# A change to a kernel

A Trainium2 kernel in Tile. Each change is traced through the code before it is run; then its result is given, and at the end why.

## The inputs

From the reference program:

~~~python
D_MODEL = 2048
BATCH = 1
SEQ = 1024
DEPTH = 1
D_MIX = D_MODEL
RET_HEAD_DIM = 128
RET_HEADS = (D_MIX // 2) // RET_HEAD_DIM
RET_WIDTH = RET_HEADS * RET_HEAD_DIM
RET_CHUNK = 128
RET_THETA = 10000.0
RET_DECAY_BASE = 5
GN_EPS = 1e-5
ATT_HEAD_DIM = 128
ATT_HEADS = (D_MIX - RET_WIDTH) // ATT_HEAD_DIM
ATT_KV_HEADS = 2
ATT_WIDTH = ATT_HEADS * ATT_HEAD_DIM
ATT_KV_WIDTH = ATT_KV_HEADS * ATT_HEAD_DIM
WINDOW = 128
ATT_BLOCK = 128
ROPE_THETA = 500000.0
ROPE_DIMS = ATT_HEAD_DIM // 4
NORM_EPS = 1e-6
MASK_VALUE = -1e30
D_IN_PROJ = 4 * RET_WIDTH + 2 * ATT_WIDTH + 2 * ATT_KV_WIDTH
kernel_name = "hybrid_retention_window_gqa_block"
_drawn_inputs = setup_inputs
def setup_inputs(seed: int = 0) -> dict:
    key = jax.random.key(seed)
    ks = jax.random.split(key, 10)
    x = jax.random.normal(ks[0], (BATCH, SEQ, D_MODEL), jnp.float32)
    w_in = jax.random.normal(ks[1], (DEPTH, D_MODEL, D_IN_PROJ), jnp.float32) * (D_MODEL ** -0.5)
    w_out = jax.random.normal(ks[2], (DEPTH, D_MIX, D_MODEL), jnp.float32) * (D_MIX ** -0.5)
    norm_w = 1.0 + 0.01 * jax.random.normal(ks[3], (DEPTH, D_MODEL), jnp.float32)
    exps = RET_DECAY_BASE + jnp.arange(RET_HEADS, dtype=jnp.float32)
    base_logit = jnp.log(2.0 ** exps - 1.0)
    decay_fwd = base_logit[None] + 0.01 * jax.random.normal(ks[4], (DEPTH, RET_HEADS), jnp.float32)
    decay_bwd = base_logit[None] + 0.01 * jax.random.normal(ks[5], (DEPTH, RET_HEADS), jnp.float32)
    gn_w = 1.0 + 0.01 * jax.random.normal(ks[6], (DEPTH, RET_WIDTH), jnp.float32)
    gn_b = 0.01 * jax.random.normal(ks[7], (DEPTH, RET_WIDTH), jnp.float32)
    sink = jax.random.normal(ks[8], (DEPTH, ATT_HEADS), jnp.float32)
    final_norm_w = 1.0 + 0.01 * jax.random.normal(ks[9], (D_MODEL,), jnp.float32)
    return {"x": x, "w_in": w_in, "w_out": w_out, "norm_w": norm_w,
            "decay_fwd": decay_fwd, "decay_bwd": decay_bwd, "gn_w": gn_w, "gn_b": gn_b,
            "sink": sink, "final_norm_w": final_norm_w}
def setup_inputs(seed=0):
    import zlib
    import numpy as np
    out = dict(_drawn_inputs(seed))
    spreads = {}
    factors = {'norm_w': 7.269, 'gn_w': 8.0, 'gn_b': 8.0, 'sink': 8.0, 'final_norm_w': 5.569}
    for name, (base, spread) in spreads.items():
        noise = np.random.default_rng([zlib.crc32(name.encode()), seed]).standard_normal(out[name].shape)
        drawn = base * np.exp(spread * noise) if base else spread * noise
        out[name] = __import__('jax').numpy.asarray(drawn.astype(out[name].dtype))
    for name, factor in factors.items():
        out[name] = (out[name] * factor).astype(out[name].dtype)
    return out
~~~

## The kernel

This version passes the check below. Parts that the changes do not touch are left out, as marked.

~~~python
from collections import deque
from contextlib import ExitStack
import concourse.bass as bass
import concourse.tile as tile
from concourse import mybir
from concourse.masks import make_identity
from concourse._compat import with_exitstack
F32 = mybir.dt.float32
F32R = mybir.dt.float32r
BF16 = mybir.dt.bfloat16
AF = mybir.ActivationFunctionType
ALU = mybir.AluOpType
AX = mybir.AxisListType
PSUM = bass.MemoryType.PSUM
DRAM = bass.MemoryType.DRAM
P = 128
S = 1024
D = 2048
KT = D // P
NT = S // P
HALF = 512
RH = 8
AH = 8
KVH = 2
GN_EPS = 1e-5
NORM_EPS = 1e-6
SCALE = float(P) ** -0.5
M = 4
PRODUCTS = (1, 2, 6, 5, 7, 3, 4)
ON_X = (1, 6, 7, 4)
BLOCKS = {
# ... lines 32 to 34 left out
T_RQ, T_RK, T_RV, T_RG, T_AQ, T_AK, T_AV, T_AG = 0, 8, 16, 24, 32, 40, 42, 44
EARLY = ("akv", "aq0", "aq1", "rk0", "rq0")
LATE = ("rv0", "rk1", "rq1", "rv1")
GATES = ("ag0", "ag1", "rg0", "rg1")
PHASES = ((0, EARLY), (1, EARLY + LATE), (0, LATE + GATES), (1, GATES))
AHEAD = 2
ORDERED = {getattr(mybir.EngineType, n) for n in ("PE", "SP", "Pool", "Activation", "DVE")}
# ... lines 42 to 48 left out
):
    nc = tc.nc
    x, w_in, w_out, out = x[0], w_in[0], w_out[0], out[0]
    const = ctx.enter_context(tc.tile_pool(name="const", bufs=1))
    dram = ctx.enter_context(tc.tile_pool(name="dram", bufs=1, space=DRAM))
    psp = ctx.enter_context(tc.tile_pool(name="psp", bufs=4, space=PSUM))
    def right(name):
        return tc.tile_pool(name=name, bufs=1, reuse_waits="tile", side="right")
    def pj():
        return psp.tile([P, HALF], F32, name="pj", tag="pj", bufs=4)
    def ax():
        return psp.tile([P, HALF], F32, name="ax", tag="ax", bufs=4)
    def low(dst, src, high):
        nc.vector.tensor_tensor(out=dst, in0=src, in1=high.bitcast(F32), op=ALU.subtract)
    def split(dst_h, dst_l, src):
        nc.scalar.copy(out=dst_h, in_=src)
        low(dst_l, src, dst_h)
    def add(dst, a, b):
        nc.vector.tensor_tensor(out=dst, in0=a, in1=b, op=ALU.add)
    def sub(dst, a, b):
        return nc.vector.tensor_tensor(out=dst, in0=a, in1=b, op=ALU.subtract)
    def mm3(po, aH, aL, bH, bL, first=True, last=True, **kw):
        nc.tensor.matmul(po, aH, bH, start=first, stop=False, **kw)
        nc.tensor.matmul(po, aH, bL, start=False, stop=False, **kw)
        nc.tensor.matmul(po, aL, bH, start=False, stop=last, **kw)
    def behind(it, ins):
        if it:
            tc.keep_in_program_order(ins)
    def blk(i, n=1):
        return slice(i * P, (i + n) * P)
    def half(i):
        return slice(i * HALF, (i + 1) * HALF)
    def chunks(t):
        return t.rearrange("p (c e) -> p c e", e=P)
    ctx.enter_context(tc.manual_schedule(engines={mybir.EngineType.PE, mybir.EngineType.SP, mybir.EngineType.Pool}))
    jobs = []
    def start(job):
        if next(job, True) is None:
            jobs.append(job)
    def tick():
        jobs[:] = [j for j in jobs if next(j, True) is None]
    def idle(n):
        for _ in range(n):
            yield
    def together(*parts):
        parts = list(parts)
        while parts:
            parts = [p for p in parts if next(p, True) is None]
            yield
    pr = [dram.tile([P, S], F32, name=f"pr{i}") for i in range(52)]
    mix = [dram.tile([P, S], F32, name=f"mix{i}") for i in range(KT)]
    kept = [{i: dram.tile([P, 2, M, HALF], F32R, name=f"kept{k}_{i}") for i in PRODUCTS} for k in range(2)]
    ident = const.tile([P, P], F32, name="ident")
    make_identity(nc, ident)
    vec_t = const.tile([P, KT + 2 * RH], F32, name="vec_t")
    nw, gw, gb = vec_t[:, 0:KT], vec_t[:, KT:KT + RH], vec_t[:, KT + RH:]
    rms = const.tile([P, NT], F32, name="rms")
    neg_half = const.tile([P, NT], F32, name="neg_half")
    nc.vector.memset(neg_half, -0.5)
    combp = ctx.enter_context(tc.tile_pool(name="comb", bufs=1))
    wp = ctx.enter_context(tc.tile_pool(name="wp", bufs=1))
    w_v = w_in.rearrange("(k p) c -> p k c", p=P)
    def comb_tile(i):
        return combp.tile([P, 2, M, HALF], F32R, name=f"c{i}", tag=f"c{i}")
    def ct():
        return wp.tile([P, HALF], F32, name="ct", tag="ct", bufs=8)
    def operand(src, k0=0, k1=M):
        wH, wL = (wp.tile([P, M, 2 * P], F32R, name=n, tag=n, bufs=AHEAD) for n in ("wH", "wL"))
        split(wH[:, k0:k1], wL[:, k0:k1], src[:, k0:k1])
        return wH, wL
    def quarter(part, b, n, k):
        t = wp.tile([P, M, 2 * P], F32, name=f"a{n}{k}", tag=f"a{n}{k}")
        k0, c0 = (2 * part + k - 1) * M, BLOCKS[b] + 2 * P * (n - 1)
        nc.sync.dma_start(out=t, in_=w_v[:, k0:k0 + M, c0:c0 + 2 * P])
        return t
    QUARTERS = ((1, 1), (1, 2), (2, 1), (2, 2))
    units = [(part, b) for part, blocks in PHASES for b in blocks]
    w_next = {}
    def operands():
        for u in range(len(units)):
            a = dict(w_next)
            if u == 0:
                for (n, k), last in zip(QUARTERS + QUARTERS[:2], (False, False, True, True, True, True)):
                    if (n, k, last) == (1, 1, False):
                        op = operand(a[n, k], 0, 2)
                        yield
                        split(*(t[:, 2:4] for t in op), a[n, k][:, 2:4])
                        yield op
                        continue
                    op = operand(a[n, k])
                    if last:
                        w_next[n, k] = quarter(*units[1], n, k)
                    yield op
                continue
            def then(n, k):
                if u + 1 < len(units):
                    w_next[n, k] = quarter(*units[u + 1], n, k)
                else:
                    place_free(n, k)
            a11, a12, a21, a22 = (a[q] for q in QUARTERS)
            yield operand(a11)
            op = operand(a12)
            s2 = wp.tile([P, M, 2 * P], F32, name="s2", tag="s2")
            behind(clock[0] >= 33, sub(a11, a11, a21))
            sub(s2, a22, a11)
            yield op
            yield operand(s2)
            add(a21, a21, a22)
            op = operand(a21)
            then(2, 1)
            yield op
            op = operand(a11)
            sub(s2, a12, s2)
            then(1, 1)
            if u + 1 < len(units):
                then(1, 2)
            yield op
            op = operand(s2)
            if u + 1 == len(units):
                then(1, 2)
            yield op
            op = operand(a22)
            then(2, 2)
            yield op
    def combine(b11, b12, b21, b22, tmp, sink):
        t = {1: b11, 2: b21, 7: b12, 3: b22}
        def sums():
            t1, t2 = tmp(), tmp()
            sub(t1, b12, b11)
            sub(t2, b22, t1)
            t.update({5: t1, 6: t2, 4: t2})
        def put(i):
            if i == 7:
                sub(b12, b22, b12)
            if i == 4:
                sub(t[4], b21, t[4])
            split(*sink(i), t[i])
        return sums, put
    done, seen = set(), set()
    comb = {}
    stores = []
    def flush():
        for first, dst, t in stores:
            if first:
                nc.sync.dma_start(out=dst, in_=t)
            else:
                nc.gpsimd.dma_start(out=dst, in_=t, accum_op=ALU.add)
        stores.clear()
    def evict(b, i, a, bank, held):
        def store(n, m, t):
            stores.append((b not in seen, pr[BLOCKS[b] // P + 2 * n + a][:, half(m)], t))
        if i in (1, 6, 5, 4):
            t = ct()
            nc.scalar.copy(out=t, in_=bank)
            if i == 4:
                store(1, 0, t)
            else:
                held[i, a] = t
        else:
            t = held.pop(({2: 1, 7: 5, 3: 6}[i], a))
            add(t, bank, t)
            store(*{2: (0, 0), 7: (1, 1), 3: (0, 1)}[i], t)
    ops, ready = operands(), deque()
    unscaled = []
    def prepare():
        if (op := next(ops, None)) is not None:
            ready.append(op)
    def first_block(b, of):
        ops_, t = {}, 0
        for m, order in ((0, QUARTERS), (1, QUARTERS[2:] + QUARTERS[:2])):
            for n, k in order:
                if k == 1:
                    banks = [pj(), pj()]
                if t not in (3, 4):
                    prepare()
                if t not in (4, 5):
                    ops_[n, k] = ready.popleft()
                wH, wL = ops_[n, k]
                for q in range(M):
                    if q == M - 1:
                        flush()
                    for a in range(2):
                        cH, cL = of[k, m]
                        mm3(banks[a], wH[:, q, blk(a)], wL[:, q, blk(a)], cH[:, q], cL[:, q], k == 1 and q == 0, k == 2 and q == M - 1)
                        if k == 2 and q == M - 1:
                            e = ct()
                            nc.scalar.copy(out=e, in_=banks[a])
                            (unscaled if m == 0 else stores).append((True, pr[BLOCKS[b] // P + 2 * (n - 1) + a][:, half(m)], e))
                    advance()
                t += 1
        seen.add(b)
        on_done(0, b)
    def project(on_done, on_free):
        for p, (part, blocks) in enumerate(PHASES):
            for b in blocks:
                if b == blocks[0] and p == 0:
                    first_block(b, quarters)
                    continue
                X, Y = [pj(), pj()], [pj(), pj()]
                held = {}
                for i in PRODUCTS:
                    prepare()
                    wH, wL = ready.popleft()
                    bank, c = (X if i in ON_X else Y), comb[i]
                    for k in range(M):
                        if k == M - 1:
                            flush()
                        for a in range(2):
                            w = blk(a)
                            mm3(bank[a], wH[:, k, w], wL[:, k, w], c[:, 0, k], c[:, 1, k],
                                k == 0 and i in (1, 2, 5), k == M - 1, skip_group_check=True)
                            if k == M - 1:
                                evict(b, i, a, bank[a], held)
# ... lines 262 to 269 left out
    PART = D // 2
    stp_ = ExitStack()
    st = stp_.enter_context(right("st"))
    src0 = st.tile([P, 2, M, S], F32, name="src", tag="src")
    xh = {}
    xs = {}
    for i, of in ((7, [(t, 0) for t in range(4)]), (5, [(t, 1) for t in range(4)]), (6, [(4, 0), (4, 1), (5, 0), (5, 1)]),
                  (4, [(6, 0), (6, 1), (7, 0), (7, 1)])):
        xs[i] = combp.tile([P, 4, PART], F32, name="xt", tag=f"c{i}")
        xh.update({of[j]: xs[i][:, j] for j in range(4)})
    junk = combp.tile([P, 2, PART], BF16, name="junk", tag="c3")
    def load_x(q, t):
        q.dma_start(out=xh[t, 0][:, half(0)], in_=x[blk(t), half(0)])
    def load_xs(dst, t, n, c):
        nc.sync.dma_start(out=dst, in_=x[blk(t, n), c].rearrange("(t p) c -> p t c", p=P))
    ssx = st.tile([P, 3, NT], F32, name="ssx")
    def squares(t, i, act, q=None):
        c, to = slice(0, PART) if q is None else half(q), 2 if i == 1 else q or 0
        if act:
            nc.scalar.activation(out=junk[:, 0, c], in_=xh[t, i][:, c], func=AF.Square, accum_out=ssx[:, to, t:t + 1])
        else:
            nc.vector.tensor_tensor_reduce(out=junk[:, 1, c], in0=xh[t, i][:, c], in1=xh[t, i][:, c], scale=1.0, scalar=0.0,
                                           op0=ALU.mult, op1=ALU.add, accum_out=ssx[:, to, t:t + 1])
    def factors_of(a, b):
        rs, ss = rms[:, a:b], ssx[:, :, a:b]
        if a < 4:
            add(ss[:, 0], ss[:, 0], ss[:, 1])
        nc.vector.scalar_tensor_tensor(out=rs, in0=ss[:, 0], scalar=D * NORM_EPS, in1=ss[:, 2], op0=ALU.add, op1=ALU.add)
        nc.gpsimd.tensor_tensor(out=rs, in0=rs, in1=neg_half[:, a:b], op=ALU.pow)
    def scale_x(t):
        if t == NT - 1:
            nc.scalar.activation(out=xh[t, 0], in_=xh[t, 0], func=AF.Copy, scale=rms[:, t:t + 1])
        else:
            nc.vector.tensor_scalar(out=xh[t, 0], in0=xh[t, 0], scalar1=rms[:, t:t + 1], scalar2=None, op0=ALU.mult)
    def turn(dst, parts, k):
        pt = ax()
        for i, part in enumerate(parts):
            nc.tensor.transpose(pt[:, blk(i)], part, ident)
        nc.scalar.activation(out=dst, in_=pt, func=AF.Copy, scale=nw[:, k:k + 1])
    def turn_x(m, k):
        turn(src0[:, k // M, k % M, half(m)], [xh[4 * m + i, 0][:, blk(k)] for i in range(4)], k)
    def keep(part):
        for i in PRODUCTS:
            for hl in range(2):
                assert held_part[i] == part
                nc.sync.dma_start(out=kept[part][i][:, hl].bitcast(F32), in_=comb[i][:, hl].bitcast(F32))
                yield from idle(6 if part == 0 else 12)
        kept_parts.add(part)
    held_part, kept_parts = {}, set()
    parts = [[], []]
    def parts_of(part, src):
        parts[part] += [combine(*(src[:, s, 2 * j:2 * j + 2, half(m)] for s in range(2) for m in range(2)),
                                lambda: st.tile([P, 2, HALF], F32, name="tt", bufs=4),
                                lambda i, j=j: tuple(comb[i][:, hl, 2 * j:2 * j + 2] for hl in range(2))) for j in range(2)]
    def hold(i, part):
        comb[i] = comb_tile(i)
        held_part[i] = part
    def second_part():
        x2 = x[:, PART:].rearrange("s (h c) -> s h c", h=2)
        src = None
        for j in range(2):
            for m in range(2):
                xp = []
                for t in range(4 * m, 4 * m + 4):
                    xp.append(st.tile([P, 2, 2 * P], F32, name="xp", bufs=4))
                    nc.sync.dma_start(out=xp[-1], in_=x2[blk(t), :, 2 * P * j:2 * P * (j + 1)])
                yield from idle(10)
                for i in range(4):
                    nc.vector.tensor_scalar(out=xp[i], in0=xp[i], scalar1=rms[:, 4 * m + i:4 * m + i + 1], scalar2=None, op0=ALU.mult)
                yield from idle(3)
                if src is None:
                    src = st.tile([P, 2, M, S], F32, name="src", tag="src")
                for s in range(2):
                    for i in range(2):
                        turn(src[:, s, 2 * j + i, half(m)], [xp[t][:, s, blk(i)] for t in range(4)], (2 + s) * M + 2 * j + i)
                        yield
        parts_of(1, src)
        for sums, _ in parts[1]:
            yield from idle(4)
            sums()
    vec = st.tile([KT, P], F32, name="vec")
    all_manual = ExitStack()
    all_manual.enter_context(tc.manual_schedule(engines=ORDERED))
    a11 = w_next[1, 1] = wp.tile([P, M, 2 * P], F32, name="a11", tag="a11")
    def half_of_a11(k0):
        c0 = BLOCKS[units[0][1]]
        nc.sync.dma_start(out=a11[:, k0:k0 + 2], in_=w_v[:, k0:k0 + 2, c0:c0 + 2 * P])
    load_x(nc.sync, 0)
    nc.scalar.dma_start(out=vec, in_=norm_w[0].rearrange("(k p) -> k p", p=P))
    half_of_a11(0)
    load_x(nc.scalar, 1)
    load_x(nc.sync, 2)
    load_x(nc.scalar, 3)
    half_of_a11(2)
    load_xs(xs[7][:, :, half(1)], 0, 4, half(1))
    w_next[1, 2] = quarter(*units[0], 1, 2)
    def load_row(t):
        nc.sync.dma_start(out=xs[6 if t < 6 else 4][:, t % 2 * 2:t % 2 * 2 + 2].rearrange("p a b -> p (a b)"), in_=x[blk(t)])
    load_row(4)
    w_next[2, 1] = quarter(*units[0], 2, 1)
    load_row(5)
    w_next[2, 2] = quarter(*units[0], 2, 2)
    load_row(6)
    load_row(7)
    for t in (0, 2):
        load_xs(xs[5][:, t:t + 2], t, 2, slice(PART, D))
    def rotate(pool, table, sets):
        for m in range(2):
            cs = [pool.tile([P, HALF], F32, name=f"rt{k}") for k in range(2)]
            for k in range(2):
                nc.sync.dma_start(out=cs[k], in_=table[:, k, half(m)])
            for of in sets:
                ts = [pool.tile([P, HALF], F32, name=f"rx{k}") for k in range(2)]
                for t, runs in zip(ts, of):
                    n = runs[0][2]
                    for i, (c, r, _) in enumerate(runs):
                        nc.sync.dma_start(out=t[i * n:(i + 1) * n], in_=pr[c][r:r + n, half(m)])
                yield from idle(5)
                n = of[0][0][2]
                u = slice(0, n * len(of[0]))
                for t, f in zip(ts, cs):
                    behind(True, nc.vector.tensor_tensor(out=t[u], in0=t[u], in1=f[u], op=ALU.mult))
                yield
                add(ts[0][u], ts[0][u], ts[1][u])
                yield from idle(2)
                for i, (c, r, _) in enumerate(of[0]):
                    nc.sync.dma_start(out=pr[c][r:r + n, half(m)], in_=ts[0][i * n:(i + 1) * n])
                yield
    def rotate_att(pool, *sets):
        return rotate(pool, rot_a, [([(c, 0, 32) for c in tiles], [(c, r, 16) for c in tiles for r in (16, 0)]) for tiles in sets])
    def transposed(src):
        for b in range(2):
            pt = ax()
            for t in range(4):
                nc.tensor.transpose(pt[:, blk(t)], src[:, blk(b * 4 + t)], ident)
            yield b, pt
    clock = [0]
    since = {}
    finished = set()
    def needs(*blocks):
        while not all(b in done for b in blocks):
            yield
        while clock[0] < max(since[b] for b in blocks) + 8:
            yield
    def attention():
        with right("att") as att:
            bnd = att.tile([P, 3 * P], F32, name="bnd")
            nc.sync.dma_start(out=bnd, in_=band)
            snk = att.tile([P, AH], F32, name="snk")
            nc.sync.dma_start(out=snk, in_=sink.to_broadcast([P, AH]))
            kv = {}
            def fetch(n, c):
                kv[n] = att.tile([P, S], F32, name="ld", bufs=2)
                nc.sync.dma_start(out=kv[n], in_=pr[c])
            def take_k():
                kv["k"] = kH, kL = [att.tile([P, S], F32R, name="k" + c) for c in "HL"]
                split(kH, kL, kv["ldk"])
            def take_v():
                kv["v"] = vH, vL = [att.tile([P, NT, P], F32R, name="v" + c) for c in "HL"]
                for b, pt in transposed(kv["ldv"]):
                    split(vH[:, 4 * b:4 * b + 4], vL[:, 4 * b:4 * b + 4], chunks(pt))
                    yield
            def heads(i):
                q = att.tile([P, 2, S], F32, name="q")
                for h in range(2):
                    nc.sync.dma_start(out=q[:, h], in_=pr[T_AQ + i + h])
                (kH, kL), (vH, vL) = kv["k"], kv["v"]
                st = {}
                def window(n):
                    return max(n - 1, 0), min(n + 2, NT)
                def queries(n):
                    st["q", n] = qH, qL = [att.tile([P, 2, P], F32R, name="qb" + c, bufs=2) for c in "HL"]
                    split(qH, qL, q[:, :, blk(n)])
                def scores(n):
                    lo, hi = window(n)
                    w = (hi - lo) * P
                    moff = (lo - n + 1) * P
                    qH, qL = st.pop(("q", n))
                    for h in range(2):
                        sp = ax()
                        mm3(sp[:, 0:w], qH[:, h], qL[:, h], kH[:, lo * P:hi * P], kL[:, lo * P:hi * P])
                        st["s", n, h] = s = att.tile([P, 3 * P + 1], F32, name="s", bufs=4)
                        sink_h = snk[:, i + h:i + h + 1]
                        nm = att.tile([P, 1], F32, name="nm", bufs=4)
# ... lines 454 to 457 left out
                        den = att.tile([P, 1], F32, name="den", bufs=4)
                        nc.scalar.activation(out=s[:, 0:w + 1], in_=s[:, 0:w + 1], func=AF.Exp, scale=-1.0, bias=nm, accum_out=den)
                        nc.vector.reciprocal(out=den, in_=den)
                        nc.vector.tensor_scalar(out=s[:, 0:w], in0=s[:, 0:w], scalar1=den, scalar2=None, op0=ALU.mult)
                def turn(n):
                    lo, hi = window(n)
                    st["p", n] = pH, pL = [att.tile([P, 3, 2, P], F32R, name="p" + c) for c in "HL"]
                    for h in range(2):
                        s, pt = st.pop(("s", n, h)), ax()
                        for j in range(hi - lo):
                            nc.tensor.transpose(pt[:, blk(j)], s[:, blk(j)], ident)
                        split(pH[:, 0:hi - lo, h], pL[:, 0:hi - lo, h], chunks(pt[:, 0:(hi - lo) * P]))
                def values(n):
                    lo, hi = window(n)
                    pH, pL = st.pop(("p", n))
                    if n % 2 == 0:
                        st["po"] = ax()
                    po = st["po"].rearrange("p (n h e) -> p n h e", n=2, h=2)
                    for j in range(hi - lo):
                        mm3(po[:, n % 2], vH[:, lo + j], vL[:, lo + j], pH[:, j], pL[:, j], j == 0, j == hi - lo - 1)
                    if n % 2 == 1:
                        nc.scalar.copy(out=q[:, :, blk(n - 1, 2)].rearrange("p h (n e) -> p n h e", n=2), in_=po)
                    if n % 4 == 3:
                        for h in range(2):
# ... lines 482 to 506 left out
            def later():
                yield from needs("aq1")
                yield from rotate_att(att, range(T_AQ + 4, T_AQ + 8))
# ... lines 510 to 522 left out
    lg, qd, kd, cd = (const.tile([P, H2], F32, name=n) for n in ("lg", "qd", "kd", "cd"))
    def decays():
        passing = wp.tile([P, 4 * H2 + 5 + P], F32, name="passing", tag="ct", bufs=8)
        dec, au, az, aq = (passing[:, i * H2:(i + 1) * H2] for i in range(4))
        stp, gn = passing[:, 4 * H2:4 * H2 + 5], passing[0:H2, 4 * H2 + 5:]
        for r0, of in ((0, gn_w), (RH, gn_b)):
# ... lines 529 to 535 left out
        nc.scalar.copy(out=vec_t[:, KT:], in_=pt[:, 0:H2])
# ... lines 537 to 559 left out
    def retention():
        with right("ret") as ret:
            df = ret.tile([P, P], F32, name="df")
            db = ret.tile([P, P], F32, name="db")
# ... lines 564 to 567 left out
            rot = ret.tile([P, 2, S], F32, name="rot")
            HP = P // 2
            def fetch(name, c, h):
                t = ret.tile([P, S], F32, name=name, tag=name)
                nc.sync.dma_start(out=t, in_=pr[c + h])
                beside = []
                def pair(i):
                    beside.append(ret.tile([P, HALF], F32, name="rx", tag="sd" if h == 0 and c == T_RQ else "rx", bufs=2))
                    for r in (0, HP):
                        nc.sync.dma_start(out=beside[i][r:r + HP], in_=pr[c + h][HP - r:P - r, half(i)])
# ... lines 578 to 588 left out
            def fetch_v(h):
                yield from needs("rv" + str(h // 4))
                t = ret.tile([P, S], F32, name="vT", tag="vdq")
                nc.sync.dma_start(out=t, in_=pr[T_RV + h])
                yield from idle(5)
                vs[h] = t
            def next_of(name, c, h):
                if h < RH:
                    yield from idle(2)
                    yield from needs(("rk" if c == T_RK else "rq") + str(h // 4))
                    yield from fetch(name, c, h)
            def head(h):
                dT = ret.tile([P, P], F32, name="dT", tag="dT")
# ... lines 602 to 610 left out
                for b in range(2):
# ... lines 612 to 616 left out
                    sd = ret.tile([P, 4, P], F32, name="sd", tag="sd", bufs=2)
# ... lines 618 to 622 left out
                v = ret.tile([P, NT, P], F32, name="v_tok")
# ... lines 624 to 628 left out
                k_tok = ret.tile([P, NT, P], F32, name="k_tok", tag="y")
# ... lines 630 to 633 left out
                vd = ret.tile([P, NT, 2, P], F32, name="vd", tag="vdq")
# ... lines 635 to 637 left out
                sH, sL = (ret.tile([P, 2 * NT - 2, P], F32R, name="s" + c) for c in "HL")
                prev = None
                def outer(i0):
                    kvp = ax()
                    todo = []
                    for i in range(i0, min(i0 + 2, NT - 1)):
                        for d in range(2):
                            c, to = (NT - 1 - i, NT - 2 - i) if d else (i, i + 1)
                            p = kvp[:, blk(len(todo))]
                            nc.tensor.matmul(p, k_tok[:, c], vd[:, c, d], start=True, stop=True)
                            todo.append((i, d, to, p))
                    return todo
                ahead = outer(0)
                yield
                for i0 in range(2, NT + 2, 2):
                    todo, ahead = ahead, (outer(i0) if i0 < NT else None)
                    for i, d, to, p in todo:
                        if d == 0:
                            cur = ret.tile([P, 2, P], F32, name="st", bufs=2)
                        if i == 0:
                            nc.vector.tensor_copy(out=cur[:, d], in_=p)
                        else:
                            nc.vector.scalar_tensor_tensor(out=cur[:, d], in0=prev[:, d], scalar=cd[:, d * RH + h:d * RH + h + 1],
                                                           in1=p, op0=ALU.mult, op1=ALU.add)
                        split(sH[:, 2 * to + d - 1], sL[:, 2 * to + d - 1], cur[:, d])
                        if d == 1:
                            prev = cur
                    yield
                qhl = ret.tile([P, 2, S], F32R, name="qhl", tag="vdq")
                qH, qL = qhl[:, 0], qhl[:, 1]
                split(qH, qL, qT)
                start(next_of("qT", T_RQ, h + 1))
                y = ret.tile([P, NT, P], F32, name="y", tag="y")
                bn = ret.tile([P, NT, 6], F32, name="bn")
                mv = ret.tile([P, NT, 2], F32, name="mv")
                yield from idle(2)
                def cross(c0):
                    cr = ax().rearrange("p (c d e) -> p c d e", d=2, e=P)
                    for t in range(2):
                        c = c0 + t
                        lo, hi = (1 if c == 0 else 0), (1 if c == NT - 1 else 2)
                        mm3(cr[:, t, lo:hi], qH[:, blk(c)], qL[:, blk(c)], *(s[:, 2 * c + lo - 1:2 * c + hi - 1] for s in (sH, sL)))
                    yield
                    for d in range(2):
# ... lines 682 to 687 left out
                def inner(b):
                    yi = ax()
                    for t in range(4):
                        nc.tensor.matmul(yi[:, blk(t)], sds[b][:, t], v[:, 4 * b + t], start=True, stop=True)
                    nc.scalar.copy(out=y[:, 4 * b:4 * b + 4], in_=chunks(yi))
                    yield
                yield from inner(0)
# ... lines 695 to 701 left out
            def normed(h, y, bn, mv):
# ... lines 703 to 707 left out
                rs = ret.tile([P, NT], F32, name="rstd")
                nc.vector.tensor_scalar(out=rs, in0=mv[:, :, 1], scalar1=GN_EPS, scalar2=None, op0=ALU.add)
                nc.gpsimd.tensor_tensor(out=rs, in0=rs, in1=neg_half, op=ALU.pow)
                yield from idle(2)
# ... lines 712 to 724 left out
                yield
                for dst, yo in outs:
                    nc.sync.dma_start(out=dst, in_=yo)
                finished.add(h)
            def heads():
# ... lines 730 to 744 left out
    def advance():
        clock[0] += 1
        if clock[0] == 33:
            all_manual.close()
        tick()
    parts_of(0, src0)
    quarters = {}
    def turn_and_split(s, k, t):
        turn_x(1, s * M + k)
        split(t[:, 0, k], t[:, 1, k], src0[:, s, k, half(1)])
    def rounded(s, k, pt):
        nc.scalar.activation(out=comb[s + 1][:, 0, k], in_=pt, func=AF.Copy, scale=nw[:, s * M + k:s * M + k + 1])
    def left_over(s, k, pt):
        t = comb[s + 1]
        nc.vector.scalar_tensor_tensor(out=t[:, 1, k], in0=pt, scalar=nw[:, s * M + k:s * M + k + 1], in1=t[:, 0, k].bitcast(F32),
                                       op0=ALU.mult, op1=ALU.subtract)
    def keep_bank(s, k, pt):
        to, w = src0[:, s, k, half(0)], nw[:, s * M + k:s * M + k + 1]
        if k % 2:
            nc.scalar.activation(out=to, in_=pt, func=AF.Copy, scale=w)
        else:
            nc.vector.tensor_scalar(out=to, in0=pt, scalar1=w, scalar2=None, op0=ALU.mult)
    def rest_of_first():
        yield
        for k in range(M):
            yield
            pt = ax()
            for t in range(4):
                nc.tensor.transpose(pt[:, blk(t)], xh[t, 0][:, blk(M + k)], ident)
            for read in (rounded, keep_bank, left_over) if k % 2 else (rounded, left_over, keep_bank):
                read(1, k, pt)
            squares(k, 0, k % 2 == 0, 1)
    def sums_of_x():
        ready = {8: (4, 6), 11: (6, 8), 17: (0, 4)}
        both = {5: 4, 7: 5, 8: 6, 10: 7}
        second = {13: 0, 14: 1, 15: 2, 16: 3}
        scaled = {9: (4,), 11: (5,), 12: (6, 7)}
        for n in range(1, 18):
            yield
            if n in ready:
                factors_of(*ready[n])
            if n in both:
                squares(both[n], 0, True)
                squares(both[n], 1, False)
            for t in scaled.get(n, ()):
                scale_x(t)
            if n in second:
                squares(second[n], 1, n < 15)
    def scale_first():
        factors, rows = ct(), ct()
        nc.vector.tensor_copy(out=chunks(factors), in_=rms[:, 0:4].rearrange("p (t o) -> p t o", o=1).broadcast_to([P, 4, P]))
        yield from idle(2)
        pt = ax()
        for t in range(4):
            nc.tensor.transpose(pt[:, blk(t)], factors[:, blk(t)], ident)
        nc.scalar.copy(out=rows, in_=pt)
        yield
        def scale(t):
            nc.vector.tensor_tensor(out=t, in0=t, in1=rows, op=ALU.mult)
        for s in range(2):
            for k in range(M):
                scale(src0[:, s, k, half(0)])
                if k % 2:
                    yield
        yield from idle(31 - clock[0])
        for first, dst, e in unscaled:
            scale(e)
            stores.append((first, dst, e))
            yield
    def rest_of_x():
        yield from idle(15)
        b12 = combp.tile([P, 2, M, HALF], F32R, name="b12", tag="c7")
        for s in range(2):
            if s == 1:
                hold(3, 0)
            t = comb[3] if s else b12
            quarters[s + 1, 1] = t[:, 0], t[:, 1]
            for k in range(M):
                turn_and_split(s, k, t)
                if (s, k) == (0, 3):
                    start(scale_first())
                yield
        yield from idle(23 - clock[0])
        for i in (1, 2):
            for _, put in parts[0]:
                put(i)
                yield
        yield from idle(31 - clock[0])
        for sums, _ in parts[0]:
            sums()
            yield
        for i in (6, 5, 7, 4):
            hold(i, 0)
            yield from idle({6: 31, 5: 37, 7: 42, 4: 48}[i] - clock[0])
            for _, put in parts[0]:
                put(i)
                yield
        start(keep(0))
        start(second_part())
        yield from idle(60)
        start(decays())
    pts = [ax() for k in range(M)]
    idling = pj()
    def turn_ident(n):
        for _ in range(n):
            nc.tensor.matmul(idling[:, 0:P], ident, ident, start=True, stop=True)
    for i in (1, 2):
        hold(i, 0)
        quarters[i, 0] = comb[i][:, 0], comb[i][:, 1]
    turn_ident(8)
    for t in range(4):
        for k in range(M):
            nc.tensor.transpose(pts[k][:, blk(t)], xh[t, 0][:, blk(k)], ident)
        if t == 0:
            squares(t, 0, True, 0)
            pv = pj()
            nc.tensor.transpose(pv[:, 0:KT], vec, ident[0:KT, 0:KT])
            nc.scalar.copy(out=vec_t[:, 0:KT], in_=pv[:, 0:KT])
            nc.vector.tensor_scalar(out=nw, in0=nw, scalar1=D ** 0.5, scalar2=None, op0=ALU.mult)
        if t == 1:
            squares(t, 0, False, 0)
            prepare()
        turn_ident(2)
    for k in range(M):
        rounded(0, k, pts[k])
        left_over(0, k, pts[k])
        if k == 1:
            prepare()
    for k in range(M):
        keep_bank(0, k, pts[k])
    for t in (2, 3):
        squares(t, 0, t == 2, 0)
    for job in (rest_of_first(), rest_of_x(), sums_of_x()):
        start(job)
    to_load = deque()
    def reload(part):
        yield
        while to_load:
            i = to_load.popleft()
            for hl in range(2):
                nc.sync.dma_start(out=comb[i][:, hl].bitcast(F32), in_=kept[part][i][:, hl].bitcast(F32))
                yield from idle(3)
# ... lines 887 to 904 left out
    def on_done(p, b):
        if b in done:
            since.setdefault(b, clock[0])
        if p == 1 and b == "akv":
            start(attention())
        if p == 2 and b == "rq1":
            start(residual())
    GROUPS = D // HALF
    OUT = ((0, 0), (0, 1), (1, 0), (1, 1))
    res = [dram.tile([P, D], F32, name=f"res{t}") for t in range(NT)]
# ... lines 915 to 919 left out
    def residual():
        for t in range(NT):
            nc.sync.dma_start(out=res[t], in_=x[blk(t)])
            yield from idle(12)
    PLACES = {(1, 1): (("wp", "a21"), ("wp", "a11")), (1, 2): (("wo", "r0"), ("wo", "r1")),
              (2, 1): (("wp", "a12"), ("wp", "s2")), (2, 2): (("wp", "a22"), ("wo", "r2"))}
    wo_next = {q: [None, None] for q in QUARTERS}
    def half_quarter(u, n, k, j, place):
        part, pair = OUT[u]
        pool, tag = place[j]
        t = pools[pool].tile([P, 2, HALF], F32, name=tag, tag=tag)
        k0 = (RH if part == 0 else 0) + (k - 1) * M + 2 * j
        nc.sync.dma_start(out=t, in_=wo_v[:, k0:k0 + 2, half(2 * pair + n - 1)])
        return t
    def place_free(n, k):
        for q, j in {(2, 1): (((1, 1), 0),), (1, 1): (((1, 1), 1),), (1, 2): (((2, 1), 0), ((2, 1), 1)), (2, 2): (((2, 2), 0),)}[n, k]:
            wo_next[q][j] = half_quarter(0, *q, j, PLACES[q])
    def wide(src):
        wH, wL = (wp.tile([P, 2, HALF], F32R, name=n, tag=n, bufs=AHEAD) for n in ("wH", "wL"))
        split(wH, wL, src)
        return wH, wL
    def out_operands():
        at = dict(PLACES)
        for u in range(len(OUT)):
            a11, a12, a21, a22 = (list(wo_next[q]) for q in QUARTERS)
            def then(n, k, j, place):
                if u + 1 < len(OUT):
                    wo_next[n, k][j] = half_quarter(u + 1, n, k, j, place)
            for j in range(2):
                yield wide(a11[j])
            for j in range(2):
                op = wide(a12[j])
                sub(a11[j], a11[j], a21[j])
                add(a21[j], a21[j], a22[j])
                sub(a22[j], a22[j], a11[j])
                yield op
            for j in range(2):
                yield wide(a22[j])
            if u == len(OUT) - 1:
                again = combp.tile([P, 2, 2, HALF], F32, name="again", tag="c1")
# ... lines 960 to 962 left out
                for j in range(2):
                    op = wide(a11[j])
                    sub(a12[j], a12[j], a22[j])
                    yield op
# ... lines 967 to 969 left out
                final = combp.tile([P, 2, 2, 2, HALF], F32R, name="final", tag="c1")
                for j in range(2):
                    split(final[:, 0, j], final[:, 1, j], a12[j])
                yield op
                yield wide(a21[1])
# ... lines 975 to 981 left out
            for j in range(2):
                op = wide(a11[j])
                then(1, 1, j, at[1, 1])
                sub(a12[j], a12[j], a22[j])
# ... lines 986 to 995 left out
            at = {(1, 1): at[1, 1], (1, 2): at[2, 2], (2, 1): at[1, 2], (2, 2): at[2, 1]}
    def all_operands(first):
        yield from first
        yield from out_operands()
# ... lines 1000 to 1002 left out
    def gating():
        pools["wo"] = wo = wo_.enter_context(right("wo"))
        def first_of_out():
            yield from idle(30)
            for j in range(2):
                wo_next[1, 2][j] = half_quarter(0, 1, 2, j, PLACES[1, 2])
                yield from idle(4)
            wo_next[2, 2][1] = half_quarter(0, 2, 2, 1, PLACES[2, 2])
        start(first_of_out())
        sty = sty_.enter_context(right("sty"))
        def operand_tiles(part, gates):
            yield from needs(gates[0])
            src = sty.tile([P, 2, M, S], F32, name="ysrc", tag="ysrc")
            tt = [sty.tile([P, 2, HALF], F32, name="yt", tag=f"yt{j}") for j in range(2)]
            places = [t.rearrange("p a b -> p (a b)") for t in tt] + [wo.tile([P, S], F32, name="g", tag="g")]
            todo, mixed = deque(), []
            def mix_in():
                d, g = todo.popleft()
                nc.scalar.activation(out=g, in_=g, func=AF.Silu)
                nc.vector.tensor_tensor(out=d, in0=d, in1=g, op=ALU.mult)
                mixed.append(d)
# ... lines 1024 to 1039 left out
            def put(i, j):
                b11, b12, b21, b22 = (src[:, s, 2 * j:2 * j + 2, half(m)] for s in range(2) for m in range(2))
                if i == 6:
                    sub(b11, b12, b11)
                    sub(tt[j], b22, b11)
                if i == 7:
                    sub(b12, b22, b12)
                if i == 4:
                    sub(tt[j], b21, tt[j])
                split(*(comb[i][:, hl, 2 * j:2 * j + 2] for hl in range(2)), {1: b11, 2: b21, 6: tt[j], 5: b11, 7: b12, 3: b22, 4: tt[j]}[i])
            def puts():
                for i in PRODUCTS:
                    while i not in free or len(mixed) < (M if i == 1 else 2 * M):
                        yield
                    for j in range(2):
                        put(i, j)
                        yield
                    placed.add((part, i))
# ... lines 1058 to 1063 left out
        pools["fw"] = fw = op.tile([P, D], F32, name="fw")
        pools["ssq"] = op.tile([P, NT, GROUPS], F32, name="ssq")
# ... lines 1066 to 1068 left out
    def prefill(u, n, m):
        for t in range(M):
            if (n, m) == (1, 1):
                e = ct()
            else:
                e = pools["op"].tile([P, HALF], F32, name="r", tag=f"r{n}{m}{t}")
            rt[u, n, m, t] = e
            nc.sync.dma_start(out=e, in_=res[4 * (m - 1) + t][:, half(2 * OUT[u][1] + n - 1)])
    at_now, later = [0], []
    def after(steps, what, *args):
        later.append((at_now[0] + steps, what, args))
        later.sort(key=lambda e: e[0])
    def due(every=False):
        while later and (every or later[0][0] <= at_now[0]):
            _, what, args = later.pop(0)
            what(*args)
    def summed(u, n, m, t):
        r, tt, g = rt[u, n, m, t], 4 * (m - 1) + t, 2 * OUT[u][1] + n - 1
# ... lines 1087 to 1089 left out
        junk = op.tile([P, HALF], BF16, name="junk", bufs=1)
        if whole:
            rs = op.tile([P, 1], F32, name="rs", bufs=4)
# ... lines 1093 to 1106 left out
    def weighted(r, tt, g, last):
        op, fw, ssq = (pools[n] for n in ("op", "fw", "ssq"))
        nc.vector.tensor_tensor(out=r, in0=r, in1=fw[:, half(g)], op=ALU.mult)
        if last:
            part[tt] = op.tile([P, 1], F32, name="part", bufs=8)
            nc.vector.tensor_reduce(out=part[tt], in_=ssq[:, tt, 0:3], axis=AX.X, op=ALU.add)
            nc.vector.tensor_scalar(out=part[tt], in0=part[tt], scalar1=NORM_EPS, scalar2=None, op0=ALU.add)
    def finish(rs, r, r1, tt, g):
        g1 = 4 * OUT[3][1] + 1 - g
        fw, row = pools["fw"], rows_a[tt]
        nc.vector.scalar_tensor_tensor(out=row[:, half(g)], in0=r, scalar=rs, in1=fw[:, half(g)], op0=ALU.mult, op1=ALU.mult)
        nc.vector.tensor_scalar(out=row[:, half(g1)], in0=r1, scalar1=rs, scalar2=None, op0=ALU.mult)
        nc.scalar.mul(row[:, PAIR0], row[:, PAIR0], rs)
        if tt == NT - 1:
            nc.scalar.dma_start(out=out[blk(tt), PAIR0], in_=row[:, PAIR0])
            nc.sync.dma_start(out=out[blk(tt), D // 2:], in_=row[:, D // 2:])
        else:
            nc.sync.dma_start(out=out[blk(tt)], in_=row)
    PAIR0 = slice(0, D // 2)
    FIRST_OF = {2: 1, 7: 5, 3: 6}
    LAST = ((1,), (2,), (6,), (7,), (4,), (5, 3))
    ENDS = {False: (2, 7, 3, 4), True: (2, 4, 5, 3)}
    TO = {1: (1, 1), 2: (1, 1), 6: (1, 2), 3: (1, 2), 5: (2, 2), 7: (2, 2), 4: (2, 1)}
# ... lines 1130 to 1147 left out
    for u in range(len(OUT)):
        X, Y = ([b() for t in range(M)] for b in ((ax, pj) if u % 2 == 0 else (pj, ax)))
        held = {}
        if u >= 2:
            prefill(u, 1, 1)
        for group in LAST if u == 3 else [(i,) for i in PRODUCTS]:
# ... lines 1154 to 1188 left out
            if u == 3 and i in (2, 6, 7, 4):
                ra = combp.tile([P, 2, D], F32, name="ra", tag=f"c{i}")
# ... lines 1191 to 1196 left out
def _tables():
    import numpy as np
    f32 = np.float32
    def angles(half, theta):
        inv = (np.float64(theta) ** (-np.arange(half) / half)).astype(f32)
        a = (inv[:, None] * np.arange(S, dtype=f32)[None, :]).astype(np.float64)
        return np.cos(a).astype(f32), np.sin(a).astype(f32)
    def rotation(half, theta):
        c, s = angles(half, theta)
        t = np.stack([np.concatenate([c, c]), np.concatenate([-s, s])], 1)
        return np.tile(t, (P // (2 * half), 1, 1))
# ... lines 1208 to 1218 left out
_INS = ["x", "w_in", "w_out", "norm_w", "decay_fwd", "decay_bwd", "gn_w", "gn_b", "sink", "final_norm_w"]
_OUTS = [((1, S, D), "float32")]
def kernel(**inputs):
# ... lines 1222 to 1230 left out
    for name, v in given.items():
        a = _np.ascontiguousarray(v)
        arrays[f"in_{name}_dram"] = a
        args.append(nc.dram_tensor(f"in_{name}_dram", a.shape, _mybir.dt.from_np(a.dtype), kind="ExternalInput").ap())
    for i, (shape, dtype) in enumerate(_OUTS):
        dt = _mybir.dt.from_np(_np.dtype(dtype))
        args.append(nc.dram_tensor(f"out_{i}_dram", shape, dt, kind="ExternalOutput").ap())
# ... lines 1238 to 1242 left out
~~~

## The check

Each version is built for the chip and then run in the instruction-level simulator with its race detector on. The run must end, and the outputs must be finite and agree with the reference within bounds. A version can fail by a data race, a semaphore race, a deadlock, NaN or inf, wrong values, a read of memory that it has not written, or a refusal by the build. The simulator fills memory that was never written with NaN and refuses most reads of bytes that still belong to an earlier tile. Tile gives a tile its slot at its first write; tiles of one tag take their slots in the order in which the code first writes them, while other ready work may be reordered; a deadlock over slots is found when the kernel is built. The race detector takes semaphore waits and drains, with what follows from them, as order. Queue order serves between TensorE's matmuls and transposes, except in the row-tile case below; on another engine it does not order a compute instruction's write after an earlier compute instruction's read, whatever the distance. It also counts as data races, when nothing orders them, two engines on one PSUM bank and 32-partition quadrant, reads included; two matmuls from different row tiles of one tiling mode into one bank and quadrant; and two Pool instructions in which different Q7 cores both read or both write the same 16 partitions, the cores being counted from each operand's start partition. A wait on an engine's compute instruction covers its earlier compute instructions. Most reads of SBUF or PSUM bytes last written under another tensor's name are refused, padding included.

## Change 1, to the kernel above

~~~diff
--- before.py
+++ after.py
@@ -129,13 +129,7 @@
             a = dict(w_next)
             if u == 0:
                 for (n, k), last in zip(QUARTERS + QUARTERS[:2], (False, False, True, True, True, True)):
-                    if (n, k, last) == (1, 1, False):
-                        op = operand(a[n, k], 0, 2)
-                        yield
-                        split(*(t[:, 2:4] for t in op), a[n, k][:, 2:4])
-                        yield op
-                        continue
-                    op = operand(a[n, k])
+                    op = operand(a[n, k], 0, 2 if (n, k, last) == (1, 1, False) else M)
                     if last:
                         w_next[n, k] = quarter(*units[1], n, k)
                     yield op
@@ -219,7 +213,7 @@
             for n, k in order:
                 if k == 1:
                     banks = [pj(), pj()]
-                if t not in (3, 4):
+                if t not in (0, 3, 4):
                     prepare()
                 if t not in (4, 5):
                     ops_[n, k] = ready.popleft()
@@ -277,11 +271,12 @@
                   (4, [(6, 0), (6, 1), (7, 0), (7, 1)])):
         xs[i] = combp.tile([P, 4, PART], F32, name="xt", tag=f"c{i}")
         xh.update({of[j]: xs[i][:, j] for j in range(4)})
-    junk = combp.tile([P, 2, PART], BF16, name="junk", tag="c3")
-    def load_x(q, t):
-        q.dma_start(out=xh[t, 0][:, half(0)], in_=x[blk(t), half(0)])
-    def load_xs(dst, t, n, c):
-        nc.sync.dma_start(out=dst, in_=x[blk(t, n), c].rearrange("(t p) c -> p t c", p=P))
+    junk = st.tile([P, 2, PART], BF16, name="junk", tag="tt", bufs=4)
+    def load_xs(q, dst, t, n, c):
+        q.dma_start(out=dst, in_=x[blk(t, n), c].rearrange("(t p) c -> p t c", p=P))
+    def load_first(q, t, c):
+        c = blk(2 * c, 2)
+        load_xs(q, xs[7][:, t:t + 2, c], t, 2, c)
     ssx = st.tile([P, 3, NT], F32, name="ssx")
     def squares(t, i, act, q=None):
         c, to = slice(0, PART) if q is None else half(q), 2 if i == 1 else q or 0
@@ -354,14 +349,14 @@
     def half_of_a11(k0):
         c0 = BLOCKS[units[0][1]]
         nc.sync.dma_start(out=a11[:, k0:k0 + 2], in_=w_v[:, k0:k0 + 2, c0:c0 + 2 * P])
-    load_x(nc.sync, 0)
+    load_first(nc.sync, 0, 0)
     nc.scalar.dma_start(out=vec, in_=norm_w[0].rearrange("(k p) -> k p", p=P))
     half_of_a11(0)
-    load_x(nc.scalar, 1)
-    load_x(nc.sync, 2)
-    load_x(nc.scalar, 3)
+    load_first(nc.scalar, 2, 0)
+    load_first(nc.sync, 0, 1)
+    load_first(nc.scalar, 2, 1)
     half_of_a11(2)
-    load_xs(xs[7][:, :, half(1)], 0, 4, half(1))
+    load_xs(nc.sync, xs[7][:, :, half(1)], 0, 4, half(1))
     w_next[1, 2] = quarter(*units[0], 1, 2)
     def load_row(t):
         nc.sync.dma_start(out=xs[6 if t < 6 else 4][:, t % 2 * 2:t % 2 * 2 + 2].rearrange("p a b -> p (a b)"), in_=x[blk(t)])
@@ -371,8 +366,6 @@
     w_next[2, 2] = quarter(*units[0], 2, 2)
     load_row(6)
     load_row(7)
-    for t in (0, 2):
-        load_xs(xs[5][:, t:t + 2], t, 2, slice(PART, D))
     def rotate(pool, table, sets):
         for m in range(2):
             cs = [pool.tile([P, HALF], F32, name=f"rt{k}") for k in range(2)]
@@ -764,10 +757,26 @@
             nc.scalar.activation(out=to, in_=pt, func=AF.Copy, scale=w)
         else:
             nc.vector.tensor_scalar(out=to, in0=pt, scalar1=w, scalar2=None, op0=ALU.mult)
+    def first_of_first(c):
+        for t in range(4):
+            for k in (2 * c, 2 * c + 1):
+                nc.tensor.transpose(pts[k][:, blk(t)], xh[t, 0][:, blk(k)], ident)
+        if c == 0:
+            prepare()
+        else:
+            split(*(t[:, 2:4] for t in ops_of_a11), a11[:, 2:4])
+        for k in (2 * c, 2 * c + 1):
+            rounded(0, k, pts[k])
+            left_over(0, k, pts[k])
+        for k in (2 * c, 2 * c + 1):
+            keep_bank(0, k, pts[k])
     def rest_of_first():
         yield
+        first_of_first(1)
         for k in range(M):
             yield
+            if k == 1:
+                prepare()
             pt = ax()
             for t in range(4):
                 nc.tensor.transpose(pt[:, blk(t)], xh[t, 0][:, blk(M + k)], ident)
@@ -775,12 +784,16 @@
                 read(1, k, pt)
             squares(k, 0, k % 2 == 0, 1)
     def sums_of_x():
-        ready = {8: (4, 6), 11: (6, 8), 17: (0, 4)}
+        ready = {8: (4, 6), 11: (6, 8), 19: (0, 4)}
         both = {5: 4, 7: 5, 8: 6, 10: 7}
-        second = {13: 0, 14: 1, 15: 2, 16: 3}
+        first = {11: (0, 1), 12: (2,), 13: (3,)}
+        second = {15: 0, 16: 1, 17: 2, 18: 3}
         scaled = {9: (4,), 11: (5,), 12: (6, 7)}
-        for n in range(1, 18):
+        for n in range(1, 20):
             yield
+            if n == 9:
+                for t in (0, 2):
+                    load_xs(nc.sync, xs[5][:, t:t + 2], t, 2, slice(PART, D))
             if n in ready:
                 factors_of(*ready[n])
             if n in both:
@@ -788,9 +801,15 @@
                 squares(both[n], 1, False)
             for t in scaled.get(n, ()):
                 scale_x(t)
+            for t in first.get(n, ()):
+                squares(t, 0, n < 13, 0)
             if n in second:
-                squares(second[n], 1, n < 15)
+                squares(second[n], 1, n == 18)
+                if n == 18:
+                    start(scale_first())
     def scale_first():
+        yield
+        yield
         factors, rows = ct(), ct()
         nc.vector.tensor_copy(out=chunks(factors), in_=rms[:, 0:4].rearrange("p (t o) -> p t o", o=1).broadcast_to([P, 4, P]))
         yield from idle(2)
@@ -812,7 +831,7 @@
             stores.append((first, dst, e))
             yield
     def rest_of_x():
-        yield from idle(15)
+        yield from idle(14)
         b12 = combp.tile([P, 2, M, HALF], F32R, name="b12", tag="c7")
         for s in range(2):
             if s == 1:
@@ -821,8 +840,6 @@
             quarters[s + 1, 1] = t[:, 0], t[:, 1]
             for k in range(M):
                 turn_and_split(s, k, t)
-                if (s, k) == (0, 3):
-                    start(scale_first())
                 yield
         yield from idle(23 - clock[0])
         for i in (1, 2):
@@ -851,29 +868,14 @@
     for i in (1, 2):
         hold(i, 0)
         quarters[i, 0] = comb[i][:, 0], comb[i][:, 1]
-    turn_ident(8)
-    for t in range(4):
-        for k in range(M):
-            nc.tensor.transpose(pts[k][:, blk(t)], xh[t, 0][:, blk(k)], ident)
-        if t == 0:
-            squares(t, 0, True, 0)
-            pv = pj()
-            nc.tensor.transpose(pv[:, 0:KT], vec, ident[0:KT, 0:KT])
-            nc.scalar.copy(out=vec_t[:, 0:KT], in_=pv[:, 0:KT])
-            nc.vector.tensor_scalar(out=nw, in0=nw, scalar1=D ** 0.5, scalar2=None, op0=ALU.mult)
-        if t == 1:
-            squares(t, 0, False, 0)
-            prepare()
-        turn_ident(2)
-    for k in range(M):
-        rounded(0, k, pts[k])
-        left_over(0, k, pts[k])
-        if k == 1:
-            prepare()
-    for k in range(M):
-        keep_bank(0, k, pts[k])
-    for t in (2, 3):
-        squares(t, 0, t == 2, 0)
+    turn_ident(6)
+    pv = pj()
+    nc.tensor.transpose(pv[:, 0:KT], vec, ident[0:KT, 0:KT])
+    nc.scalar.copy(out=vec_t[:, 0:KT], in_=pv[:, 0:KT])
+    nc.vector.tensor_scalar(out=nw, in0=nw, scalar1=D ** 0.5, scalar2=None, op0=ALU.mult)
+    turn_ident(2)
+    first_of_first(0)
+    ops_of_a11 = ready[0]
     for job in (rest_of_first(), rest_of_x(), sums_of_x()):
         start(job)
     to_load = deque()
~~~

### Trace

1. Hunks in order.
 - `operands`: the bare first-trip yield is gone, and the first operand splits only `a11[:, 0:2]`.
 - `first_block`: no `prepare()` at t=0.
 - `junk`: moves from `combp` tag `c3` to `st` tag `tt`. `load_x` becomes `load_first`, and `load_xs` takes a queue.
 - Prologue loads: four [P,2,256] pieces of `xs[7]` replace four row loads; the `xs[5]` loads leave the prologue.
 - `first_of_first(c)`: new. `rest_of_first` runs `first_of_first(1)` and one `prepare()`.
 - `sums_of_x`: 19 steps, with the `xs[5]` load at n=9, first-half squares at 11 to 13, and `second` at 15 to 18. It starts `scale_first`, which gains two yields.
 - `rest_of_x`: `idle(14)`; it no longer starts `scale_first`.
 - The main prologue is rewritten; `ops_of_a11` is new.

2. Tick arithmetic. `start` runs a job to its first yield, and each q of `first_block` ends in `advance()`, so q of trip t runs with clock 4t+q. Tick 1 resumes `rest_of_first` into `first_of_first(1)`; its k bodies run at ticks 2 to 5. `sums_of_x` runs body n at tick n. `idle(14)` spends one yield in `start`, so `rest_of_x` turns s=0 at ticks 14 to 17 and s=1 at 18 to 21.

3. Are the operands counted correctly? The generator now gives a11, a12, a21, a22, a11, a12, then the next unit's first. Calls of `prepare()`: one in `first_of_first(0)`, one at tick 3 (k == 1), then t=1, 2, 5, 6, 7. That is seven calls for seven operands. Pops: t=0 a11, t=1 a12, t=2 a21, t=3 a22, t=6 a11, t=7 a12; t=4 and 5 reuse `ops_[2, 1]` and `ops_[2, 2]`. Tick 3 precedes the pop at t=1 (clock 4). With `AHEAD = 2`, a21 takes a11's slots at t=1 after all t=0 matmuls have been issued. The a11 operand at t=5 takes a21's slots after t=4. No wait points forward.

4. Are halves of `wH`, `wL` or `comb[1]` read unwritten? At t=0, q=0 reads only index 0: `first_of_first(0)` splits `a11[:, 0:2]` and writes `comb[1]` k=0, 1. `advance()` after q=0 runs `split(*(t[:, 2:4] for t in ops_of_a11), a11[:, 2:4])` and writes k=2, 3 before q=2. `ops_of_a11 = ready[0]` is assigned before the jobs start and before the pop; c == 0 does not read it. `ready` there is the deque, since the dict of that name is local to `sums_of_x`. `comb[2]` index 0 is written at tick 2 and index 3 at tick 5. The first t=1 read, q=0, is at clock 4, and q=3 at clock 7. Closed.

5. Loads. `load_first(q, t, c)` copies x[128t:128t+256, 256c:256c+256] to `xs[7][:, t:t + 2, c]`, [P,2,256] on both sides. The calls with (t, c) = (0,0), (2,0), (0,1), (2,1) cover all four rows of columns 0 to 511, and the later load covers 512 to 1023. `first_of_first(0)` transposes columns 0 to 255, c=1 columns 256 to 511. Every element lands once and before its reader in the program.

6. PSUM. `pts[0]` and `pts[1]` are first written in the prologue, `pts[2]` and `pts[3]` at tick 1. Could a later `ax()` take its slot ahead of these? The next one is at tick 2, so the order is pts 0 to 3, then `pt`, in four slots. The fifth waits for reads of one of pts 0 to 3, which precede it on ACT and DVE. `idling`, `pv` and the first two `banks` fill the four `pj` slots; the next pair, at t=2, reuses banks whose accesses are all earlier. The Trainium skill's PSUM page makes two engines on one bank and quadrant an error; `rounded`, `left_over` and `keep_bank` touch one tile in one bank, and Tile's bank-level dependencies serialize them. `pv` is transposed and `nw` is scaled before the first `rounded`.

7. Slot `c7`. `b12` is first written at tick 14 and shares `c7` with `xs[7]`. Suspicion: do the postponed squares still read `xs[7]` after that? `first = {11: (0, 1), 12: (2,), 13: (3,)}` ends at tick 13; the half(1) squares and transposes end at tick 5. `scale_x` touches only t of 4 and above. The last reader is issued one tick before the writer, so no cycle forms.

8. Slots `c3`, `tt`, `c5`. `junk` holds 2·1024·2 = 4096 bytes and `tt` 2·512·4 = 4096, both with `bufs=4`, so the tag does not grow. `junk` is written from tick 2 to 18 and never read. `sums()` takes four `tt` tiles at ticks 31 and 32, when the fourth can have junk's slot; each is written whole by `sub` before use. `comb[3]`, held at tick 18, no longer meets `junk`, so squares on tick 18 do no harm. `xs[5]` is first written at tick 9, read at 15 to 18, and `hold(5)` writes at 37. Its DMAs stand on SP behind quarter loads for a21 and a22, which wait for splits issued at clocks 4 and 8; those splits do not depend on `xs[5]`.

9. Sums. `factors_of(4, 6)` at 8 follows the squares at 5 and 7; `factors_of(6, 8)` at 11 follows 8 and 10. `factors_of(0, 4)` at 19 needs ssx rows 0 (11 to 13), 1 (2 to 5) and 2 (15 to 18): all written. Rows 4 to 7 are scaled by tick 12, before `turn_x` at 14.

10. `scale_first` against `factors_of(0, 4)`. It is started at tick 18 inside `tick`'s iteration. The comprehension reaches the appended job, so both added yields are spent in tick 18. At tick 19 `sums_of_x`, earlier in `jobs`, issues the factors, and then `scale_first` reads `rms[:, 0:4]`. One yield fewer would have read it too early; as printed the order holds. The row transposes come at tick 21.

11. `scale_first` against the puts. Scaling of `src0` half(0) runs in ticks 22 (s=0, k 0 and 1), 23 (k 2 and 3), 24 (s=1, k 0 and 1), 25 (k 2 and 3). `rest_of_x` reaches tick 22, idles 23−22 = 1, and then put(1) runs at 23 and 24, put(2) at 25 and 26. Each put reads a pair scaled exactly one tick earlier. `combine` maps b11 to s=0, m=0 and b21 to s=1, m=0, matching. The idle before `unscaled` is then 31−26 = 5, so scaling still starts at tick 31. `ct` first writes keep their order: four `e` before clock 16, `factors` at 19, `rows` at 21, then the `e` of t=5 at clock 23.

12. The second column half. `quarters[1, 1]` is set at tick 14 and t=4 starts at clock 16 with k=0 to 2 written; q=3 comes at clock 19. `quarters[2, 1]` is set at tick 18 and index 3 at 21, while t=5 starts at clock 20 and q=3 is clock 23. Each index is written before its read.

13. No fault was found. The riskiest new access is put(1) reading `src0` one tick after its scaling, closed by `yield from idle(23 - clock[0])` against the scaling at tick 22. Next is the read of `rms[:, 0:4]` at tick 19, closed by the two yields and the job order. Both are settled by program order that Tile turns into waits. What remains open is only builder detail, such as the default tag of the `tt` tiles, which follows their name. The forecast is a pass.

Verdict before the run: it passes the check (chance of passing: 89 in 100).

### Result

The version passed the check.

## Why change 1 passed

A near version deadlocked:

~~~text
DeadlockException: Deadlock detected!
Tile b12_424 (needed by I-431, InstTensorCopy from kernel.py::64) is waiting for a slot of tag 'c7' of pool 'comb' (bufs=1); all of that tag's slots are held by xt_166.
Tile a11_539 (needed by I-540, InstDMACopy from kernel.py::122) is waiting for a slot of tag 'a11' (without tag= or offset=, a tile's tag is its name) of pool 'wp' (bufs=1); all of that tag's slots are held by a11_175.
If the tiles on a line above must be live at the same time, raise bufs= for their tag or give some of them another tag.
  line 1240, in kernel: with _tile.TileContext(nc) as tc:
~~~

From that version to this one:

~~~diff
--- before.py
+++ after.py
@@ -272,5 +272,5 @@
         xs[i] = combp.tile([P, 4, PART], F32, name="xt", tag=f"c{i}")
         xh.update({of[j]: xs[i][:, j] for j in range(4)})
-    junk = combp.tile([P, 2, PART], BF16, name="junk", tag="c3")
+    junk = st.tile([P, 2, PART], BF16, name="junk", tag="tt", bufs=4)
     def load_xs(q, dst, t, n, c):
         q.dma_start(out=dst, in_=x[blk(t, n), c].rearrange("(t p) c -> p t c", p=P))
@@ -787,5 +787,5 @@
         ready = {8: (4, 6), 11: (6, 8), 19: (0, 4)}
         both = {5: 4, 7: 5, 8: 6, 10: 7}
-        first = {11: (0, 1), 12: (2,), 14: (3,)}
+        first = {11: (0, 1), 12: (2,), 13: (3,)}
         second = {15: 0, 16: 1, 17: 2, 18: 3}
         scaled = {9: (4,), 11: (5,), 12: (6, 7)}
@@ -803,5 +803,5 @@
                 scale_x(t)
             for t in first.get(n, ()):
-                squares(t, 0, n < 14, 0)
+                squares(t, 0, n < 13, 0)
             if n in second:
                 squares(second[n], 1, n == 18)
~~~

The place most easily broken is slot `c7`, which `b12` takes over from `xs[7]`. `yield from idle(14)` puts the first write of `b12` at tick 14. The jobs start as `(rest_of_first(), rest_of_x(), sums_of_x())`, so within a tick `rest_of_x` issues before `sums_of_x`. The last read of `xs[7]` must therefore fall on tick 13 or earlier, and `first = {11: (0, 1), 12: (2,), 13: (3,)}` does that.

The near version had `14: (3,)`. There, with `n < 14` false, row 3's squares go to DVE, after that tick's `split`. The copy into `b12` waits for `xt_166` to be released. The release needs the squares, which likely stand on the ordered DVE queue behind `low`, and `low` needs the copy. That is the message's `b12_424` waiting on tag `c7`. The `a11_539` line is likely a consequence, since the later split of `a11`, by the operand prepared at t=5, stands behind the stuck copy.

The `junk` line removes a second hazard of the same shape: in `c3`, `squares(3, 1)` at tick 18 would write `junk` after `comb[3]` is first written in that tick. That deadlock is likely, but not run by itself.

The message gives the one slot of `c7` and the tile that holds it; that the slot is freed only after that tile's last access is Tile's rule, which the message does not state.

On a chip. No chip run of this version is shown, and a pass in the simulator leaves that open.

The trace in hindsight. Step 7 decided it: the last read of `xs[7]` at tick 13, the first write of `b12` at tick 14. It did not mention that `rest_of_x` precedes `sums_of_x` within a tick, which leaves no slack at all. Step 8 closed the `junk` and `comb[3]` meeting at tick 18, correctly.

Step 13 named the read of scaled `src0` by put(1) as riskiest; the near version broke at the `c7` handover of step 7. Its open doubt about the default tag of the `tt` tiles is settled by the message: without `tag=` "a tile's tag is its name". No step needed a left-out line.

To carry over. When reads of a tile are postponed past or into the step where another tile of its one-slot tag is first written, compare the ticks and also the order of the jobs within one tick. Check scratch tiles that share a tag with later operands in the same way.
